# A change to a kernel

A Trainium2 kernel in raw Bass. Each change is traced through the code before it is run; then its result is given, and at the end why.

## The inputs

From the reference program:

~~~python
D_MODEL = 1024
BATCH = 1
SEQ = 256
DEPTH = 2
HEAD_DIM = 64
GROUP_W = D_MODEL // 4
MIX_W = 4 * GROUP_W
DIFF_HEADS = GROUP_W // HEAD_DIM
DIFF_QK_DIM = HEAD_DIM // 2
CONV_W = GROUP_W
CONV_KERNEL = 31
GMLP_HEADS = GROUP_W // HEAD_DIM
GMLP_W = GROUP_W
CHUNK = 128
FOX_HEADS = GROUP_W // HEAD_DIM
FOX_W = GROUP_W
D_FF = ((8 * D_MODEL // 3 + 127) // 128) * 128
Q_BLOCK = 128
N_MOD = 9
EPS = 1e-6
NEG_INF = -1e30
DIFF_Q0 = 0
DIFF_K0 = DIFF_Q0 + DIFF_HEADS * 2 * DIFF_QK_DIM
DIFF_V0 = DIFF_K0 + DIFF_HEADS * 2 * DIFF_QK_DIM
CONV0 = DIFF_V0 + DIFF_HEADS * HEAD_DIM
GMLP0 = CONV0 + 2 * CONV_W
FOX_Q0 = GMLP0 + 2 * GMLP_W
FOX_K0 = FOX_Q0 + FOX_W
FOX_V0 = FOX_K0 + FOX_W
FOX_F0 = FOX_V0 + FOX_W
IN_COLS = FOX_F0 + FOX_HEADS
DIL_GROUPS = ((128, 1), (512, 4), (2048, 16))
HEADS_PER_DIL_GROUP = 4
N_HEADS_A = HEADS_PER_DIL_GROUP * len(DIL_GROUPS)
N_HEADS_B = 6
N_HEADS_C = 6
N_HEADS = N_HEADS_A + N_HEADS_B + N_HEADS_C
MIX_WIDTH = N_HEADS * HEAD_DIM
def setup_inputs(seed=0):
    out = dict(first_inputs(seed))
    for name, value in second_inputs(seed + 1).items():
        if name != "x":
            out[name + "_2"] = value
    return out
def setup_inputs(seed=0):
    import zlib
    import numpy as np
    out = dict(_drawn_inputs(seed))
    spreads = {}
    factors = {'diff_qk_g': 7.763,
     'diff_out_g': 5.028,
     'conv_b': 7.022,
     'conv_norm_g': 5.49,
     'conv_norm_b': 8.0,
     'gmlp_norm_g': 8.0,
     'gmlp_norm_b': 8.0,
     'gmlp_bs': 3.074,
     'fox_qk_g': 8.0}
    for name, (base, spread) in spreads.items():
        noise = np.random.default_rng([zlib.crc32(name.encode()), seed]).standard_normal(out[name].shape)
        drawn = base * np.exp(spread * noise) if base else spread * noise
        out[name] = jnp.asarray(drawn.astype(out[name].dtype))
    for name, factor in factors.items():
        out[name] = (out[name] * factor).astype(out[name].dtype)
    return out
~~~

## The kernel

This version passes the check below. Parts that the changes do not touch are left out, as marked.

~~~python
from contextlib import ExitStack
import math
import numpy as np
import concourse.bass as bass
from concourse import mybir
F32 = mybir.dt.float32
F32R = mybir.dt.float32r
ALU = mybir.AluOpType
ACT = mybir.ActivationFunctionType
AX = mybir.AxisListType
P = 128
D = 1024
S = 256
L = 2
KT = D // P
# ... lines 16 to 24 left out
RING = 4
# ... lines 26 to 40 left out
    at, parts = {}, []
    def put(name, a):
        at[name] = sum(p.shape[1] for p in parts)
# ... lines 44 to 63 left out
        for half in (0, 8):
# ... lines 65 to 77 left out
    before = (k < q).astype(np.float32)
    before = np.concatenate([before[:P, :], before[P:, P:]], axis=1)
# ... lines 80 to 99 left out
        self.part, self.layer, self.count = "pre", None, {}
    def layers(self, block):
        for layer in range(L):
# ... lines 103 to 105 left out
        self.layer = None
# ... lines 107 to 113 left out
    def step(self, mark=None, sem=None, by=1):
        s = sem or self.own
        self.count[s.name] = self.count.get(s.name, 0) + by
        if mark:
            self.plan.marks[self.part, mark] = (s.name, self.part, self.count[s.name])
        return by
    def alias(self, mark, part, other):
        self.plan.marks[self.part, mark] = self.plan.marks[part, other]
# ... lines 122 to 124 left out
        return sum(self.old.totals.get((name, q), 0) for q in PARTS[:PARTS.index(part)]) + n
    def at(self, mark=None):
        if mark is None:
            return self._value(self.own.name, self.part, self.count.get(self.own.name, 0))
        if not self.old.marks:
            return 1
        for part in PARTS[PARTS.index(self.part)::-1]:
            if (part, mark) in self.old.marks:
                return self._value(*self.old.marks[part, mark])
        raise KeyError(mark)
    def _chunks(self, phase, n, one, two):
        layer = self.layer or 0
# ... lines 137 to 139 left out
    def freed(self, phase, i, before=False):
        return self._chunks(phase, (START[phase] + i) // RING + (1 if before else 2),
                            CHUNKS["one"] // RING, CHUNKS["two"] // RING)
    def arrived(self, phase, i):
        n = START[phase] + i
        y = 2 if phase in TWO else 0
        loads = n // RING + 1 + (y if phase in TWO and n >= START["y"] else 0)
        return 16 * self._chunks(phase, loads, CHUNKS["one"] // RING, CHUNKS["two"] // RING + y)
# ... lines 148 to 157 left out
FF_PARTS = ((0, 6), (6, 6), (12, 5), (17, 5))
DN_PARTS = ((0, 8), (8, 8), (16, 8), (24, 8))
assert sum(n for _, n in FF_PARTS) == FT
# ... lines 161 to 188 left out
def between_heads():
# ... lines 190 to 195 stand in the diff
    return (SPLIT_START[phase] + i) % 2
def k_tiles(phase, i):
    if phase in ("f1out", "f2out"):
        return FF_PARTS[i % 4]
    if phase == "dn":
        return DN_PARTS[i % 4]
    if phase[0] == "z" and i < 4:
        return 4 * (i % 2), 4
    return 0, 8
# ... lines 205 to 211 left out
        self.name, self.kind, self.maps, self.out_tile, self.half = name, kind, maps, out_tile, half
# ... lines 213 to 226 left out
def place_heads(heads):
    n = {"two banks": 0, "four banks": 0, "stick banks": 0, "tp": 0, "pb": 0, "ps": 0}
    banks = {"two banks": (2, 3), "four banks": (2, 3, 0, 1), "stick banks": (2, 3, 4, 5), "pb": (4, 5)}
    last = {}
    def take(kind, size, frees):
# ... lines 232 to 235 left out
        before = last.get((kind, i))
        last[kind, i] = frees
# ... lines 238 to 258 left out
def build(nc, dram, out, at, old):
    plan = Plan()
    with ExitStack() as ctx:
        def sb(name, *shape, dtype=F32):
            return ctx.enter_context(nc.sbuf_tensor(name, [P, *shape], dtype))
# ... lines 264 to 266 left out
        ring = sb("ring", RING, 8, 256)
# ... lines 268 to 274 stand in the diff
        mod = sb("mod", MOD_TILES)
        der = sb("der", 64)
        cond = sb("cond", KT)
        norm2 = sb("norm2", 40)
# ... lines 279 to 333 left out
        ident, ones = tab("ident"), tab("ones")
        norm_total, norm_rstd = bank[:, 4, 0:S], bank[:, 4, S:2 * S]
# ... lines 336 to 338 left out
        vector_done, pool_done = sem("vector_done"), sem("pool_done")
# ... lines 340 to 344 left out
        weights_in = [sem(f"weights_in_{i}") for i in range(RING)]
# ... lines 346 to 441 left out
            def ffn(s, w_in, w_out, layer):
                for p in range(PAIRS):
                    if s == "f1" and layer == 0 and p > 0:
                        next(params, None)
                    for r in range(2):
                        if s == "f1" and layer == p == 0:
                            if r == 0:
                                continue
                        if s == "f1" and layer == 0 and (p, r) == (1, 1):
                            sp.wait_ge(tensor_done, eng.at("first ada row 3"))
                        fill(s + "in", 2 * p + r, 8, chunk(w_in, layer, 0, 8, 256 * p + r * D_FF))
                    of = ada_chunk(s + "in", p, layer)
                    if of:
                        ada_fill(*of)
                for i in range(16):
                    of = ada_chunk(s + "out", i // 4, layer) if i % 4 == 0 else None
                    if of:
                        ada_fill(*of)
                    k0, nk = FF_PARTS[i % 4]
                    fill(s + "out", i, nk, chunk(w_out, layer, k0, nk, 256 * (i // 4)))
# ... lines 462 to 511 left out
        def _(pe):
            eng = Engine(pe, tensor_done, plan, old)
            mm = pe.matmul
# ... lines 515 to 528 left out
            def half_ready(phase, i, half):
                if half == 0:
                    pe.wait_ge(weights_split, eng.split_chunk(phase, i) + 1)
                else:
                    pe.wait_ge(weights_free[slot_of(phase, i)], eng.freed(phase, i))
            def product(phase, chunks, outs, token_major=False, free=(), first=None, part=(0, 1)):
                for by, mark in free:
                    pe.wait_ge(by, eng.at(mark))
                def cols(c):
                    return (slice(0, 256), slice(c * P, (c + 1) * P)) if token_major \
                        else (slice(c * P, (c + 1) * P), slice(0, S))
                for i in chunks:
                    q = split_slot(phase, i)
                    for half, (k0, n) in enumerate(halves(phase, i)):
# ... lines 543 to 555 stand in the diff
                                                             f"half used {phase} {i}", weights_used))
            def out_product(phase, chunks, x, outs, done, free, last_x):
                total = sum(k_tiles(phase, i)[1] for i in chunks)
                for i in chunks:
# ... lines 560 to 562 left out
                    for half, (k0, n) in enumerate(halves(phase, i)):
                        half_ready(phase, i, half)
                        for c in range(2):
# ... lines 566 to 568 left out
                            ws = slice(c * P, (c + 1) * P)
                            for k in range(n):
                                kx, kw = k_tiles(phase, i)[0] + k0 + k, half * 4 + k
# ... lines 572 to 578 left out
            def plain_product(phase, chunks, x, outs, done, parts=((0, KT),), free=()):
                total = sum(n for _, n in parts)
                for i, (k0, nk) in zip(chunks, parts):
                    s = slot_of(phase, i)
                    for c in range(2):
                        if i == chunks[0]:
                            for by, mark in free[c:c + 1]:
                                pe.wait_ge(by, eng.at(mark))
                        if c == 0:
                            pe.wait_ge(weights_in[s], eng.arrived(phase, i))
                        for k in range(nk):
                            last = mm(outs[c], ring[:, s, k, c * P:(c + 1) * P], x[:, k0 + k, :],
                                      start=(k0 + k == 0), stop=(k0 + k == total - 1))
                        if c == 1:
                            last.then_inc(weights_free[s], 1)
# ... lines 594 to 604 stand in the diff
                for j in range(4):
                    js = slice(j * P, (j + 1) * P)
                    last = mm(bank[:, 7, col + j:col + j + 1], ada_acc[:, n % 2, js], ones[:, 0:1], start=True, stop=True)
# ... lines 608 to 627 left out
            def ada_turn(c):
                pe.wait_ge(scalar_done, eng.at(f"ada row {c}"))
                col = ada_column(c)
# ... lines 631 to 640 left out
            for l in range(L):
                for j in range(4):
                    turn(bank[:, 6 * l, j * P:(j + 1) * P], rows_ws[:, l, j], f"ws turned {l}" if j == 3 else None)
            ada_turn(1)
            ada_reduce(0, 0)
# ... lines 646 to 652 stand in the diff
                        free = ((silu_done, f"{s} hi {p - 2}") if r else (parts_done, f"{s} gated {p - 2}"),)
                        product(s + "in", (2 * p + r,), (b[:, 0], b[:, 1]), first=s if p == r == 0 else None,
                                free=free if p >= 2 else ())
                    of = ada_chunk(s + "in", p - 1, layer)
                    if of:
                        ada_reduce(*of)
# ... lines 659 to 665 stand in the diff
                    if of:
                        ada_reduce(*of)
# ... lines 668 to 673 left out
            def scores(hd, q, k, maps=(0, 1)):
                for m, (qi, ki, _, _) in enumerate(hd.maps):
                    if m not in maps:
                        continue
                    sbk, free = hd.sb[m]
# ... lines 679 to 691 left out
            def turned(hd, q, k, tile):
# ... lines 693 to 701 left out
                for m in range(len(hd.pb)):
                    pb, free = hd.pb[m]
# ... lines 704 to 735 left out
            for layer in eng.layers("one"):
# ... lines 737 to 743 stand in the diff
                z_free = {"dv": (vector_done, "conv in"), "fq": (scalar_done, "conv gate"),
                          "fk": (vector_done, "dq scaled"), "fv": (vector_done, "dk scaled"),
                          "gu": (scalar_done, "dv copied"), "gv": (vector_done, "fq scaled")}
                def z_unit(i):
                    name, chunks, _, tm = Z_UNITS[i]
                    b = bank[:, i % 4].rearrange("p (c s) -> p c s", c=2)
                    product("z", chunks, (b[:, 0], b[:, 1]), token_major=tm,
                            first="z" if i == 0 else None,
                            free=(z_free[name],) if name in z_free else ())
                def group_sum(name, group, b):
                    pe.wait_ge(scalar_done, eng.at(f"{name} squares"))
# ... lines 755 to 787 left out
                def between(i, rest):
# ... lines 789 to 797 left out
                    if i == 6:
                        pe.wait_ge(scalar_done, eng.at("conv squares"))
# ... lines 800 to 809 left out
# ... lines 810 to 821 stand in the diff
                def z2_unit(p, part=(0, 1)):
                    _, chunks, _, tm = Z2_UNITS[p]
                    b = (bank[:, p % 4] if p < BEFORE_HEADS else bank[:, p % 2]).rearrange("p (c s) -> p c s", c=2)
# ... lines 825 to 831 stand in the diff
                        pe.wait_ge(vector_done, eng.at(f"rotated {ROTARY[n - 2]}"))
                    mm(bank[:, 5 + n % 2], tab("rotate"), raw[:, n % 2, :], start=True, stop=True) \
# ... lines 834 to 839 left out
                pe.wait_ge(scalar_done, eng.at("z2 out 14"))
# ... lines 841 to 869 left out
# ... lines 870 to 877 stand in the diff
                    product("up", (i,), (b[:, 0], b[:, 1]), first=None if i else "up",
                            free=((parts_done, f"up split {i - 4}"),) if i >= 4 else ())
# ... lines 880 to 886 stand in the diff
            for t in range(2):
                for k in range(KT):
                    pe.wait_ge(vector_done, eng.at(f"normed k final {k}"))
# ... lines 890 to 894 left out
        def _(act):
# ... lines 896 to 912 left out
            ahead = [0]
            def round_half(phase, i, half):
                r, q = slot_of(phase, i), split_slot(phase, i)
                k0, n = halves(phase, i)[half]
                act.wait_ge(weights_used, eng.split_chunk(phase, i) * 2 + half + 1)
                f(w_hi[:, q, half * 4:half * 4 + n], ring[:, r, k0:k0 + n], ACT.Copy).then_inc(weights_rounded, 1)
            def round_chunk(phase, i):
                act.wait_ge(weights_in[slot_of(phase, i)], eng.arrived(phase, i))
                for half in range(2):
                    round_half(phase, i, half)
            def round_to(phase, n):
                for i in range(ahead[0], n + 1):
                    round_chunk(phase, i)
                ahead[0] = max(ahead[0], n + 1)
# ... lines 927 to 943 stand in the diff
                        i = f(hn[:, k, :], normed[:, k % 2], ACT.Copy)
# ... lines 945 to 955 stand in the diff
                    act.wait_ge(weights_used, eng.at(f"used {s}in {2 * p}"))
                    if p >= 2:
                        act.wait_ge(vector_done, eng.at(f"{s} mult {p - 2}"))
                    f(act_tmp[:, j], bank[:, 2 * j], ACT.Silu).then_inc(silu_done, eng.step(f"{s} silu {p}", silu_done))
                    for i in (2 * p + 2, 2 * p + 3):
                        if i < 2 * PAIRS:
                            round_chunk(s + "in", i)
                        else:
                            round_chunk(s + "out", i - 2 * PAIRS)
# ... lines 965 to 972 stand in the diff
                f(qs[:, j], bank[:, b], ACT.Square).then_inc(scalar_done, eng.step(f"{name} squares"))
            def group_rstd(name, b, j, width, after=None):
                act.wait_ge(tensor_done, eng.at(f"{name} sum"))
# ... lines 976 to 1017 left out
            def attention(heads, tile, tt, between, after):
                for i in range(len(heads) + STEPS_AFTER):
# ... lines 1020 to 1022 left out
                    for j, hd in enumerate(heads):
                        if j + lag(heads, j) == i:
                            copies(hd, tile, tt)
                    after(i)
# ... lines 1027 to 1032 stand in the diff
            copy_row(3)
# ... lines 1034 to 1046 stand in the diff
                f(cg[:], bank[:, 1].rearrange("p (c s) -> p c s", c=2), ACT.Sigmoid) \
# ... lines 1048 to 1089 left out
                def between(i):
# ... lines 1091 to 1099 left out
                    if i == 7:
                        act.wait_ge(vector_done, eng.at("heads d0 1"))
                        f(qs[:, 0], od[:].rearrange("p a s -> p (a s)"), ACT.Square) \
                            .then_inc(scalar_done, eng.step("od squares"))
                    if i == 8:
# ... lines 1105 to 1107 left out
                        for j in range(2):
                            f(mix[:, 2 + j, :], cd[:, j, :], ACT.Silu,
                              bias=par[:, R_CONV_NB + j:R_CONV_NB + j + 1],
# ... lines 1111 to 1124 stand in the diff
                    b = bank[:, p % 4] if p < BEFORE_HEADS else bank[:, p % 2]
                    if i in ROTARY:
                        if p >= 2:
                            act.wait_ge(tensor_done, eng.at(f"rotary {ROTARY[p - 2]}"))
                        f(raw[:, p % 2], b, ACT.Copy).then_inc(scalar_done, eng.step(f"z2 out {i}"))
# ... lines 1130 to 1157 left out
                for i in range(4):
                    if i == 2:
                        act.wait_ge(scalar_done, eng.at("z2 out 29"))
# ... lines 1161 to 1169 stand in the diff
                        act.wait_ge(vector_done, eng.at(f"up squared {i - 2}"))
                    f(act_tmp[:, i % 2], bank[:, i % 4], ACT.Relu).then_inc(relu_done, eng.step(f"up relu {i}", relu_done))
                    if i < 14:
                        round_chunk("up", i + 2)
                    else:
                        round_chunk("dn", i - 14)
                    act.wait_ge(vector_done, eng.at(f"up squared {i}"))
                    f(up2[:, 2 * i:2 * i + 2, 0, :], bank[:, i % 4].rearrange("p (c s) -> p c s", c=2), ACT.Copy) \
# ... lines 1178 to 1184 stand in the diff
                    f(result_rows[:, t, 512 * j:512 * (j + 1)],
# ... lines 1186 to 1189 left out
        def _(dve):
            eng = Engine(dve, vector_done, plan, old)
            tt, ts, stt = dve.tensor_tensor, dve.tensor_scalar, dve.scalar_tensor_tensor
            def col(t, i):
                return t[:, i:i + 1]
# ... lines 1195 to 1208 left out
            def modulation(layer, first, last, summed):
                if summed == (0, 3):
                    dve.wait_ge(ada_reduced, 2)
                    dve.wait_ge(tensor_done, eng.at("first ada 3"))
                else:
                    dve.wait_ge(ada_reduced, ada_sums(*summed) + 1)
                at_ = MOD_TILES if first == 0 else first
# ... lines 1216 to 1231 stand in the diff
            dve.wait_ge(tensor_done, eng.at("rows turned"))
            for l in range(L):
# ... lines 1234 to 1237 left out
            dve.tensor_copy(norm2[:], bank[:, 5, 384:424]).then_inc(vector_done, eng.step("columns"))
            for l in range(L):
                dve.wait_ge(tensor_done, eng.at(f"ws turned {l}"))
# ... lines 1241 to 1247 left out
            def scale_norm(n, gains, shift=None):
                dve.wait_ge(vector_done, eng.at())
                dve.wait_ge(scalar_done, eng.at(f"rstd {n}"))
                for k in range(KT + 1):
                    if k < KT:
                        if k >= 2 and n != "final":
                            dve.wait_ge(vector_done, eng.at())
                        stt(result[:, k] if n == "final" else normed[:, k % 2], h[:, k, :], gains(k), norm_rstd,
                            ALU.mult, ALU.mult) \
                            .then_inc(vector_done, eng.step(f"normed k {n} {k}"))
                    if k and n != "final":
                        dve.wait_ge(scalar_done, eng.at(f"hi {n} {k - 1}"))
                        if shift is None:
                            i = tt(hn_lo[:, k - 1, :], normed[:, (k - 1) % 2], hn[:, k - 1, :], ALU.subtract)
                        else:
# ... lines 1263 to 1273 stand in the diff
                        modulation(layer, 64, 72, (layer, 17))
                    of = ada_chunk(s + "in", p, layer)
                    if of:
                        ada_sum(*of)
                    dve.wait_ge(silu_done, eng.at(f"{s} silu {p}"))
                    dve.wait_ge(weights_used, eng.at(f"used {s}in {2 * p + 1}"))
                    tt(bank[:, 2 * j], act_tmp[:, j], bank[:, 2 * j + 1], ALU.mult) \
                        .then_inc(vector_done, eng.step(f"{s} mult {p}"))
                    dve.wait_ge(silu_done, eng.at(f"{s} hi {p}"))
                    tt(gated[:, 2 * p:2 * p + 2, 1, :], bank[:, 2 * j].rearrange("p (c s) -> p c s", c=2),
                       gated[:, 2 * p:2 * p + 2, 0, :], ALU.subtract).then_inc(parts_done, eng.step(f"{s} gated {p}", parts_done))
                if s == "f1":
                    modulation(layer, 16, 48, (layer, 11))
                ts(der[:, 24:32], mod[:, gate_at:gate_at + 8], 0.5, None, ALU.mult) \
                    .then_inc(vector_done, eng.step())
                dve.wait_ge(vector_done, eng.at())
                for g in range(4):
# ... lines 1291 to 1306 stand in the diff
                    t, sp_ = tile[:, hd.tp[0][0]], tile[:, hd.tp[1][0]]
# ... lines 1308 to 1400 left out
                    filler(i)
# ... lines 1402 to 1416 stand in the diff
                gated_scale(16, 56, R_NORM_G + 16).then_inc(vector_done, eng.step())
# ... lines 1418 to 1420 left out
                ts(der[:, 32:36], tab("in32", 4), col(par, R_DQ), None, ALU.mult).then_inc(vector_done, eng.step())
                ts(der[:, 36:38], tab("in64_eighth", 2), col(par, R_FQ), None, ALU.mult) \
                    .then_inc(vector_done, eng.step())
                ts(der[:, 38:39], col(par, R_DO), lam_init[:, 1:2], None, ALU.mult).then_inc(vector_done, eng.step())
# ... lines 1425 to 1526 left out
                attention(HEADS_ONE, tile1,
# ... lines 1528 to 1555 stand in the diff
                    dve.wait_ge(tensor_done, eng.at(f"rotary {i}"))
# ... lines 1557 to 1562 left out
                    tt(rot[:, 0:t], rot[:, 0:t], sinb[:, 0:t], ALU.mult).then_inc(vector_done, eng.step())
# ... lines 1564 to 1574 left out
                    else:
                        k0 = 2 * (i - 6)
# ... lines 1577 to 1582 left out
                for i in range(4):
# ... lines 1584 to 1587 left out
                    for br in range(3):
                        if br == 2:
                            dve.wait_ge(weights_free[slot_of("y", i)], eng.freed("y", i))
                        b = bank[:, 3 * (i % 2) + br].rearrange("p (c s) -> p c s", c=2)
                        g = gates[:, 8 * br + 2 * i:8 * br + 2 * i + 2, :]
                        tt(t if br else dst, b, g, ALU.mult).then_inc(vector_done, eng.step())
                        dve.wait_ge(vector_done, eng.at())
                        if br:
                            tt(dst, dst, t, ALU.add) \
# ... lines 1597 to 1612 stand in the diff
                    dve.wait_ge(relu_done, eng.at(f"up relu {i}"))
                    tt(bank[:, i % 4], act_tmp[:, i % 2], bank[:, i % 4], ALU.mult) \
                        .then_inc(vector_done, eng.step(f"up squared {i}"))
                    dve.wait_ge(relu_done, eng.at(f"up hi {i}"))
                    two = slice(2 * i, 2 * i + 2)
# ... lines 1618 to 1635 stand in the diff
    return plan
# ... lines 1637 to 1639 left out
    table, at = constant_tables()
# ... lines 1641 to 1652 left out
~~~

## The check

Each version is built for the chip and then run in the instruction-level simulator with its race detector on. The run must end, and the outputs must be finite and agree with the reference within bounds. A version can fail by a data race, a semaphore race, a deadlock, NaN or inf, wrong values, a read of memory that it has not written, or a refusal by the build. The simulator fills memory that was never written with NaN and refuses most reads of bytes that still belong to an earlier tile.

## Change 1, to the kernel above

~~~diff
--- before.py
+++ after.py
@@ -190,6 +190,7 @@
     halves_ = iter([(p, half) for p in range(BEFORE_HEADS, 30) for half in range(2)])
     return [tuple(next(halves_) for _ in range(n)) for n in (3,) * 4 + (2,) * 7 + (1,) * 8]
 Z2_BETWEEN = between_heads()
+AFTER_F2, AFTER_DN = ("f1", "z2 0"), ("z2 1", "final")
 def slot_of(phase, i):
     return (START[phase] + i) % RING
 def split_slot(phase, i):
@@ -268,7 +269,7 @@
         w_hi, w_lo = sb("w_hi", 2, 8, 256, dtype=F32R), sb("w_lo", 2, 8, 256, dtype=F32R)
         h = sb("h", KT, S)
         hn, hn_lo = sb("hn", KT, S, dtype=F32R), sb("hn_lo", KT, S, dtype=F32R)
-        square, square_sum = sb("square", S), sb("square_sum", S)
+        square, square_sum = sb("square", 2, S), sb("square_sum", S)
         rstd = sb("rstd", S)
         n_const = dram["constants"].shape[1]
         const = sb("const", n_const)
@@ -543,13 +544,20 @@
                         if half not in part:
                             continue
                         half_ready(phase, i, half)
-                        steps = [(c, k) for k in range(n) for c in range(2)] if first \
-                            else [(c, k) for c in range(2) for k in range(n)]
-                        for c, k in steps:
+                        for k in range(n if first else 0):
+                            kx, kw = k_tiles(phase, i)[0] + k0 + k, half * 4 + k
+                            pe.wait_ge(scalar_done, eng.at(f"hi {first} {kx}"))
+                            for c in range(2):
+                                ws = cols(c)[0]
+                                mm(outs[c], w_hi[:, q, kw, ws], hn[:, kx], start=kx == 0 and c == 0, stop=False)
+                                mm(outs[c], w_lo[:, q, kw, ws], hn[:, kx], start=False, stop=False)
+                            pe.wait_ge(vector_done, eng.at(f"split {first} {kx}"))
+                            for c in range(2):
+                                last = mm(outs[c], w_hi[:, q, kw, cols(c)[0]], hn_lo[:, kx],
+                                          start=False, stop=kx == KT - 1 and c == 1)
+                        for c, k in [] if first else [(c, k) for c in range(2) for k in range(n)]:
                             ws, xs = cols(c)
                             kx, kw = k_tiles(phase, i)[0] + k0 + k, half * 4 + k
-                            if first and c == 0:
-                                pe.wait_ge(vector_done, eng.at(f"split {first} {kx}"))
                             last = terms(outs[c], w_hi[:, q, kw, ws], w_lo[:, q, kw, ws], hn[:, kx, xs],
                                          hn_lo[:, kx, xs], token_major, kx == 0 and c == 0, kx == KT - 1 and c == 1)
                         last.then_inc(weights_used, eng.step(f"used {phase} {i}" if half else
@@ -594,11 +602,12 @@
                         elif i == chunks[-1]:
                             last.then_inc(tensor_done, eng.step(done))
             def norm_sum(n):
-                pe.wait_ge(vector_done, eng.at(f"seven {n}"))
+                pe.wait_ge(vector_done, eng.at(f"added {n} 5"))
                 mm(norm_total, ones, square_sum[:], start=True, stop=False)
-                pe.wait_ge(vector_done, eng.at(f"h {n}"))
-                mm(norm_total, ones, square[:], start=False, stop=True) \
-                    .then_inc(tensor_done, eng.step(f"sum {n}"))
+                for k in (6, 7):
+                    pe.wait_ge(scalar_done, eng.at(f"square {n} {k}"))
+                    last = mm(norm_total, ones, square[:, k % 2], start=False, stop=(k == 7))
+                last.then_inc(tensor_done, eng.step(f"sum {n}"))
             def ada_reduce(layer, c):
                 n, col = ada_sums(layer, c), ada_column(c)
                 pe.wait_ge(ada_summed, n + 1)
@@ -646,7 +655,7 @@
             ada_product(3, ((3, 4), (4, 4)))
             ada_reduce(0, 2)
             ada_turn(3)
-            def ffn(s, layer):
+            def ffn(s, layer, following):
                 for p in range(PAIRS):
                     for r in range(2):
                         b = bank[:, 2 * (p % 2) + r].rearrange("p (c s) -> p c s", c=2)
@@ -659,7 +668,7 @@
                 for g in range(4):
                     out_product(s + "out", tuple(range(4 * g, 4 * g + 4)), gated,
                                 (bank[:, out_bank(g, 0), 0:S], bank[:, out_bank(g, 1), 0:S]), f"{s} out {g}",
-                                ((vector_done, f"{s} squares {2 * g - 4}"), (vector_done, f"{s} squares {2 * g - 3}"))
+                                ((vector_done, f"h {following} {2 * g - 4}"), (vector_done, f"h {following} {2 * g - 3}"))
                                 if g >= 2 else ((parts_done, f"{s} gated {PAIRS - 2}"),) if g == 0 else (),
                                 f"{s} gated {PAIRS - 1}" if g == 0 else None)
                     of = ada_chunk(s + "out", g, layer)
@@ -737,7 +746,7 @@
                 par = par_all[:, layer]
                 if layer:
                     norm_sum("f1")
-                ffn("f1", layer)
+                ffn("f1", layer, "z")
                 norm_sum("z")
                 if layer == 0:
                     pe.wait_ge(params_in, 16 * n_params_total)
@@ -810,12 +819,12 @@
                 pe.wait_ge(scalar_done, eng.at("conv done"))
                 for i in range(4):
                     plain_product("o", (i,), mix, (bank[:, 2 * (i % 2), 0:S], bank[:, 2 * (i % 2) + 1, 0:S]), f"o {i}",
-                                  free=((vector_done, f"h o {2 * i - 4}"), (vector_done, f"h o {2 * i - 3}"))
+                                  free=((vector_done, f"h f2 {2 * i - 4}"), (vector_done, f"h f2 {2 * i - 3}"))
                                   if i >= 2 else ())
                 norm_sum("f2")
-                ffn("f2", layer)
+                ffn("f2", layer, AFTER_F2[layer])
             for layer in eng.layers("two"):
-                norm_sum("z2")
+                norm_sum(f"z2 {layer}")
                 def freed_by(p):
                     i = Z2_UNITS[p][0]
                     return (vector_done, f"by cos {i}") if i in ROTARY else (scalar_done, f"z2 out {i}")
@@ -825,7 +834,7 @@
                     before = p - (4 if p <= BEFORE_HEADS else 2)
                     product("z2", chunks, (b[:, 0], b[:, 1]), token_major=tm, part=part,
                             free=(freed_by(before),) if before >= 0 and 0 in part else (),
-                            first="z2" if p == 0 else None)
+                            first=f"z2 {layer}" if p == 0 else None)
                 def rotate(n):
                     pe.wait_ge(scalar_done, eng.at(f"z2 out {ROTARY[n]}"))
                     if n >= 2:
@@ -870,8 +879,8 @@
                 pe.wait_ge(vector_done, eng.at("merged 3"))
                 for i in range(4):
                     plain_product("wo", (i,), merged, (bank[:, 2 * (i % 2), 0:S], bank[:, 2 * (i % 2) + 1, 0:S]),
-                                  f"wo {i}", free=((vector_done, f"h wo {2 * i - 4}"),
-                                                   (vector_done, f"h wo {2 * i - 3}")) if i >= 2 else ())
+                                  f"wo {i}", free=((vector_done, f"h up {2 * i - 4}"),
+                                                   (vector_done, f"h up {2 * i - 3}")) if i >= 2 else ())
                 norm_sum("up")
                 for i in range(16):
                     b = bank[:, i % 4].rearrange("p (c s) -> p c s", c=2)
@@ -880,7 +889,7 @@
                 for g in range(4):
                     out_product("dn", tuple(range(4 * g, 4 * g + 4)), up2,
                                 (bank[:, 2 * (g % 2), 0:S], bank[:, 2 * (g % 2) + 1, 0:S]), f"dn out {g}",
-                                ((vector_done, f"dn squares {2 * g - 4}"), (vector_done, f"dn squares {2 * g - 3}"))
+                                ((vector_done, f"h {AFTER_DN[layer]} {2 * g - 4}"), (vector_done, f"h {AFTER_DN[layer]} {2 * g - 3}"))
                                 if g >= 2 else ((parts_done, "up split 13"),) if g == 0 else (),
                                 "up split 15" if g == 0 else None)
             norm_sum("final")
@@ -927,17 +936,21 @@
             def functions(name):
                 act.preload_act_table_set(name)
             ln_exp = "natural_log_exp_and_others"
+            def take_squares(n, ks):
+                for k in ks:
+                    act.wait_ge(vector_done, eng.at(f"h {n} {k}"))
+                    if k >= 3:
+                        act.wait_ge(vector_done, eng.at(f"added {n} {k - 2}"))
+                    f(square[:, k % 2] if k else norm_rstd, h[:, k], ACT.Square) \
+                        .then_inc(scalar_done, eng.step(f"square {n} {k}"))
             def norm_root(n):
-                functions(ln_exp)
                 act.wait_ge(tensor_done, eng.at(f"sum {n}"))
                 f(rstd[:], norm_total, ACT.Ln, bias=eps, scale=1.0 / D).then_inc(scalar_done, eng.step())
                 act.wait_ge(scalar_done, eng.at())
                 f(norm_rstd, rstd[:], ACT.Exp, scale=-0.5).then_inc(scalar_done, eng.step(f"rstd {n}"))
-            def norm(n, shift=None, begun=False):
+            def norm(n, phase, shift=None, begun=False, late=()):
                 if not begun:
                     norm_root(n)
-                if n == "final":
-                    return
                 for k in range(KT):
                     act.wait_ge(vector_done, eng.at(f"normed k {n} {k}"))
                     if shift is None:
@@ -945,11 +958,22 @@
                     else:
                         i = f(hn[:, k, :], normed[:, k % 2], ACT.Identity, bias=mod[:, shift + k:shift + k + 1])
                     i.then_inc(scalar_done, eng.step(f"hi {n} {k}"))
-                    if begun and k == 4:
-                        act.wait_ge(weights_in[1], eng.arrived("f1in", 1))
-                    if begun and k in (4, 7):
-                        round_half("f1in", 1, k // 7)
-            def ffn(s):
+                    for at_k, half in late:
+                        if k == at_k:
+                            if half == 0:
+                                act.wait_ge(weights_in[slot_of(phase, 1)], eng.arrived(phase, 1))
+                            round_half(phase, 1, half)
+            def squares_and_norm(n, phase, shift=None):
+                round_chunk(phase, 0)
+                act.wait_ge(weights_in[slot_of(phase, 1)], eng.arrived(phase, 1))
+                round_half(phase, 1, 0)
+                take_squares(n, (6, 7))
+                if phase[0] == "z":
+                    round_half(phase, 1, 1)
+                    norm(n, phase, shift)
+                else:
+                    norm(n, phase, shift, late=((4, 1),))
+            def ffn(s, following):
                 functions("silu_and_others")
                 for p in range(PAIRS):
                     j = p % 2
@@ -965,8 +989,11 @@
                     act.wait_ge(vector_done, eng.at(f"{s} mult {p}"))
                     f(gated[:, 2 * p:2 * p + 2, 0, :], bank[:, 2 * j].rearrange("p (c s) -> p c s", c=2), ACT.Copy) \
                         .then_inc(silu_done, eng.step(f"{s} hi {p}", silu_done))
+                functions(ln_exp)
                 for i in range(2, 16):
                     round_chunk(s + "out", i)
+                    if i in (5, 9, 13):
+                        take_squares(following, (i // 2 - 2, i // 2 - 1))
             def squares(name, b, j, i):
                 round_to("z", i + 1)
                 act.wait_ge(weights_used, eng.at(f"used z {i}"))
@@ -1027,6 +1054,7 @@
             def copy_row(c):
                 act.wait_ge(tensor_done, eng.at(f"first ada row {c}"))
                 f(ada_row[:, c // 2], bank[0:1, 1, :], ACT.Copy).then_inc(scalar_done, eng.step(f"ada row {c}"))
+            functions(ln_exp)
             norm_root("f1")
             copy_row(1)
             round_chunk("f1in", 0)
@@ -1034,13 +1062,12 @@
             for layer in eng.layers("one"):
                 par = par_all[:, layer]
                 if layer:
-                    ahead[0] = 0
-                    round_to("f1in", 1)
-                norm("f1", 0, begun=not layer)
-                ffn("f1")
-                ahead[0] = 0
-                round_to("z", 1)
-                norm("z", 24)
+                    squares_and_norm("f1", "f1in", 0)
+                else:
+                    norm("f1", "f1in", 0, begun=True, late=((4, 0), (7, 1)))
+                ffn("f1", "z")
+                squares_and_norm("z", "z", 24)
+                ahead[0] = 2
                 round_to("z", 4)
                 functions("sigmoid_and_others")
                 act.wait_ge(weights_used, eng.at("used z 3"))
@@ -1111,14 +1138,17 @@
                               scale=par[:, R_CONV_G + j:R_CONV_G + j + 1]) \
                                 .then_inc(scalar_done, eng.step("conv done" if j else None))
                 attention(HEADS_ONE, tile1, turned1, lambda i: None, between)
-                ahead[0] = 0
-                round_to("f2in", 1)
-                norm("f2", 48)
-                ffn("f2")
+                functions(ln_exp)
+                take_squares("f2", (0, 1))
+                round_chunk("f2in", 0)
+                take_squares("f2", (2, 3))
+                round_chunk("f2in", 1)
+                take_squares("f2", (4, 5, 6, 7))
+                norm("f2", "f2in", 48)
+                ffn("f2", AFTER_F2[layer])
             for layer in eng.layers("two"):
-                ahead[0] = 0
-                round_to("z2", 1)
-                norm("z2")
+                squares_and_norm(f"z2 {layer}", "z2")
+                ahead[0] = 2
                 def copy_out(p):
                     i, chunks, _, _ = Z2_UNITS[p]
                     act.wait_ge(weights_used, eng.at(f"used z2 {chunks[-1]}"))
@@ -1161,9 +1191,13 @@
                     for br in range(3):
                         g = gates[:, 8 * br + 2 * i:8 * br + 2 * i + 2, :]
                         f(g, g, ACT.Sigmoid).then_inc(scalar_done, eng.step(f"gate {i}" if br == 2 else None))
-                ahead[0] = 0
-                round_to("up", 1)
-                norm("up")
+                functions(ln_exp)
+                take_squares("up", (0, 1))
+                round_chunk("up", 0)
+                take_squares("up", (2, 3))
+                round_chunk("up", 1)
+                take_squares("up", (4, 5, 6, 7))
+                norm("up", "up")
                 for i in range(16):
                     act.wait_ge(weights_used, eng.at(f"used up {i}"))
                     if i >= 2:
@@ -1178,7 +1212,10 @@
                         .then_inc(relu_done, eng.step(f"up hi {i}", relu_done))
                 for i in range(2, 16):
                     round_chunk("dn", i)
-            norm("final")
+                    if i in (5, 9, 13):
+                        take_squares(AFTER_DN[layer], (i // 2 - 2, i // 2 - 1))
+            take_squares("final", (6, 7))
+            norm_root("final")
             for t in range(2):
                 for j in range(2):
                     act.wait_ge(tensor_done, eng.at(f"result turned {t} {j}"))
@@ -1216,16 +1253,13 @@
                 tt(mod[:, first:last], bank[:, 7, at_:at_ + last - first], par_all[:, layer, first:last], ALU.add) \
                     .then_inc(vector_done, eng.step())
                 dve.wait_ge(vector_done, eng.at())
-            def add_last_square(mark=None):
-                dve.wait_ge(vector_done, eng.at())
-                tt(square_sum[:], square_sum[:], square[:], ALU.add).then_inc(vector_done, eng.step(mark))
-            def take_square(hk, mark):
-                dve.wait_ge(vector_done, eng.at())
-                tt(square[:], hk, hk, ALU.mult).then_inc(vector_done, eng.step(mark))
-            def no_squares():
-                dve.memset(square[:], 0.0).then_inc(vector_done, eng.step())
-                dve.memset(square_sum[:], 0.0).then_inc(vector_done, eng.step())
-            no_squares()
+            def add_squares(n, g):
+                for k in (2 * g, 2 * g + 1):
+                    dve.wait_ge(vector_done, eng.at())
+                    dve.wait_ge(scalar_done, eng.at(f"square {n} {k}"))
+                    if k:
+                        tt(norm_rstd if k < 5 else square_sum[:], square[:, k % 2], norm_rstd, ALU.add) \
+                            .then_inc(vector_done, eng.step(f"added {n} {k}"))
             dve.wait_ge(scalar_done, eng.at("x"))
             dve.wait_ge(first_ada_in[0], 16)
             partial_sum(0, first_ada[0], bank[:, 2])
@@ -1263,11 +1297,10 @@
                             i = stt(hn_lo[:, k - 1, :], normed[:, (k - 1) % 2], col(mod, shift + k - 1),
                                     hn[:, k - 1, :], ALU.add, ALU.subtract)
                         i.then_inc(vector_done, eng.step(f"split {n} {k - 1}"))
-                no_squares()
             def gated_scale(dst, scale_at, gain_at):
                 return stt(der[:, dst:dst + 8], mod[:, scale_at:scale_at + 8], 1.0,
                            par[:, gain_at:gain_at + 8], ALU.add, ALU.mult)
-            def ffn(s, gate_at, layer):
+            def ffn(s, gate_at, layer, following):
                 for p in range(PAIRS):
                     j = p % 2
                     if (s, p) == ("f2", 3):
@@ -1291,16 +1324,16 @@
                     of = ada_chunk(s + "out", g, layer)
                     if of:
                         ada_sum(*of)
+                    if g:
+                        add_squares(following, g - 1)
                     for c in range(2):
                         k = 2 * g + c
-                        add_last_square(f"{s} added {k}")
                         if c == 0:
                             dve.wait_ge(tensor_done, eng.at(f"{s} out {g}"))
                         else:
                             dve.wait_ge(weights_used, eng.at(f"used {s}out {4 * g + 3}"))
                         stt(h[:, k], bank[:, out_bank(g, c), 0:S], col(der, 24 + k), h[:, k], ALU.mult, ALU.add) \
-                            .then_inc(vector_done, eng.step(f"{s} h {k}"))
-                        take_square(h[:, k], f"{s} squares {k}")
+                            .then_inc(vector_done, eng.step(f"h {following} {k}"))
             def maxima(hd, tile, maps=(0, 1, 2)):
                 st = stat[:, hd.u % 4]
                 if hd.kind == "stick":
@@ -1402,15 +1435,11 @@
             for layer in eng.layers("one"):
                 par = par_all[:, layer]
                 if layer:
-                    eng.alias("seven f1", "one0", "f2 added 7")
-                    eng.alias("h f1", "one0", "f2 squares 7")
                     dve.wait_ge(vector_done, eng.at())
                 modulation(layer, 0, 16, (layer, 3))
                 gated_scale(0, 8, R_NORM_G).then_inc(vector_done, eng.step())
                 scale_norm("f1", lambda k: col(der, k), 0)
-                ffn("f1", 16, layer)
-                eng.alias("seven z", f"one{layer}", "f1 added 7")
-                eng.alias("h z", f"one{layer}", "f1 squares 7")
+                ffn("f1", 16, layer, "z")
                 dve.wait_ge(vector_done, eng.at())
                 modulation(layer, 48, 64, (layer, 15))
                 gated_scale(8, 32, R_NORM_G + 8).then_inc(vector_done, eng.step())
@@ -1528,28 +1557,25 @@
                           lambda hd: od[:, hd.out_tile, :] if hd.kind == "diff" else mix[:, 6 + hd.out_tile, :],
                           between)
                 for i in range(4):
+                    if i:
+                        add_squares("f2", i - 1)
                     for c in range(2):
                         k = 2 * i + c
-                        add_last_square("seven f2" if k == KT - 1 else None)
                         if c == 0:
                             dve.wait_ge(tensor_done, eng.at(f"o {i}"))
                         else:
                             dve.wait_ge(weights_free[slot_of("o", i)], eng.freed("o", i))
                         stt(h[:, k, :], bank[:, 2 * (i % 2) + c, 0:S], col(mod, 40 + k), h[:, k, :],
-                            ALU.mult, ALU.add).then_inc(vector_done, eng.step(f"h o {k}"))
-                        take_square(h[:, k, :], "h f2" if k == KT - 1 else None)
+                            ALU.mult, ALU.add).then_inc(vector_done, eng.step(f"h f2 {k}"))
                 dve.wait_ge(vector_done, eng.at())
                 scale_norm("f2", lambda k: col(der, 16 + k), 48)
-                ffn("f2", 64, layer)
+                ffn("f2", 64, layer, AFTER_F2[layer])
             for layer in eng.layers("two"):
                 if layer == 0:
                     for dst, src in ((ident_r, "ident"), (unseen, "before_neg")):
                         dve.tensor_copy(dst[:], tab(src)).then_inc(vector_done, eng.step("unseen in parts"))
-                before = (f"two{layer - 1}", "dn") if layer else (f"one{L - 1}", "f2")
-                eng.alias("seven z2", before[0], f"{before[1]} added 7")
-                eng.alias("h z2", before[0], f"{before[1]} squares 7")
-                dve.wait_ge(vector_done, eng.at())
-                scale_norm("z2", lambda k: col(norm2, 8 * layer + k))
+                dve.wait_ge(vector_done, eng.at())
+                scale_norm(f"z2 {layer}", lambda k: col(norm2, 8 * layer + k))
                 cosb = tab("cos", S).rearrange("p (o s) -> p o s", o=1).to_broadcast([P, 2, S])
                 sinb = tab("sin", S).rearrange("p (o s) -> p o s", o=1).to_broadcast([P, 2, S])
                 for n, i in enumerate(ROTARY):
@@ -1597,16 +1623,16 @@
                                 .then_inc(vector_done, eng.step(f"merged {i}" if br == 2 else None))
                             dve.wait_ge(vector_done, eng.at())
                 for i in range(4):
+                    if i:
+                        add_squares("up", i - 1)
                     for c in range(2):
                         k = 2 * i + c
-                        add_last_square("seven up" if k == KT - 1 else None)
                         if c == 0:
                             dve.wait_ge(tensor_done, eng.at(f"wo {i}"))
                         else:
                             dve.wait_ge(weights_free[slot_of("wo", i)], eng.freed("wo", i))
                         tt(h[:, k, :], bank[:, 2 * (i % 2) + c, 0:S], h[:, k, :], ALU.add) \
-                            .then_inc(vector_done, eng.step(f"h wo {k}"))
-                        take_square(h[:, k, :], "h up" if k == KT - 1 else None)
+                            .then_inc(vector_done, eng.step(f"h up {k}"))
                 dve.wait_ge(vector_done, eng.at())
                 scale_norm("up", lambda k: col(norm2, 16 + 8 * layer + k))
                 for i in range(16):
@@ -1618,18 +1644,16 @@
                     tt(up2[:, two, 1, :], bank[:, i % 4].rearrange("p (c s) -> p c s", c=2), up2[:, two, 0, :],
                        ALU.subtract).then_inc(parts_done, eng.step(f"up split {i}", parts_done))
                 for g in range(4):
+                    if g:
+                        add_squares(AFTER_DN[layer], g - 1)
                     for c in range(2):
                         k = 2 * g + c
-                        add_last_square(f"dn added {k}")
                         if c == 0:
                             dve.wait_ge(tensor_done, eng.at(f"dn out {g}"))
                         else:
                             dve.wait_ge(weights_used, eng.at(f"used dn {4 * g + 3}"))
                         tt(h[:, k], bank[:, 2 * (g % 2) + c, 0:S], h[:, k], ALU.add) \
-                            .then_inc(vector_done, eng.step(f"dn h {k}"))
-                        take_square(h[:, k], f"dn squares {k}")
-            eng.alias("seven final", f"two{L - 1}", "dn added 7")
-            eng.alias("h final", f"two{L - 1}", "dn squares 7")
+                            .then_inc(vector_done, eng.step(f"h {AFTER_DN[layer]} {k}"))
             dve.wait_ge(vector_done, eng.at())
             scale_norm("final", lambda k: col(norm2, 32 + k))
             eng._close()
~~~

### Trace

1. Hunks in diff order.
 - `AFTER_F2`, `AFTER_DN`: names of the norm that follows `f2` and `dn`.
 - `square`: [P,S] becomes [P,2,S], 1 KiB more per partition.
 - PE `product`: with `first`, waits `hi` before the hn products and `split` before the hn_lo products.
 - PE `norm_sum`: waits `added n 5`, then `square n 6` and `square n 7`; three matmuls into bank 4.
 - PE bank-free marks become `h {following} k`; norm `z2` becomes `z2 {layer}`.
 - ACT: new `take_squares`, `squares_and_norm`, `late`; table preloads move; squares sit between weight roundings in ffn, o, wo, dn.
 - DVE: `no_squares`, `take_square`, `add_last_square` and the aliases go; `add_squares` comes, accumulating in `norm_rstd` (bank 4) and `square_sum`.

2. Is the sum complete? ACT writes square 0 to `norm_rstd` and squares 1..7 to `square[:, k%2]`. DVE calls `add_squares(n, g - 1)` for g = 1,2,3, so k = 0..5. For k = 0 there is no add. k = 1..4 do `norm_rstd = square[k%2] + norm_rstd`; k = 5 writes `square_sum[:]`. PE adds `square_sum`, then slots 0 (k=6) and 1 (k=7), with `stop=(k == 7)`. All eight squares are counted once, and nothing relies on a zeroed buffer, so dropping the memsets costs nothing here.

3. Are the operands legal? The add has one SBUF and one PSUM input and an fp32 output; the Trainium skill's PSUM page allows one PSUM tensor input and 4-byte writes. ACT `Square` from SBUF to PSUM in fp32 is allowed likewise. The matmuls take `square[:, k % 2]` as a [P,S] view. Legal.

4. Can a square slot be overwritten early? k=1 and k=2 reuse slots last read by the previous `norm_sum`; ACT passed `eng.at(f"sum {n}")` in that norm's root. k=3 waits `added n 1` (slot 1), k=4 `added n 2`, k=5 `added n 3`, k=6 `added n 4`, k=7 `added n 5`. Each names the reader of its slot. The line `if k >= 3` closes it.

5. Is `norm_rstd` safe in bank 4? Square 0 waits `h n 0`, a DVE instruction after every DVE read of the former rstd. The add for k=1 waits `square n 0` and `square n 1`; each later add waits `dve.wait_ge(vector_done, eng.at())`. PE writes `norm_total` in the same bank only after `added n 5`, the last read of the running sum. ACT's Ln and Exp follow `sum n`, so the running sum is dead when rstd lands. `start=True` clears bits, not data, and no matmul accumulates onto `norm_rstd`.

6. Do other bank 4 users overlap? `pb` and stick heads use banks 4 and 5; the heads of block one precede `o`, since `mix` needs their results, and those of block two precede `y` and `wo`. `y` reads banks `3 * (i % 2) + br`, bank 4 among them, but PE waits `merged 3` before `wo`, and `h up 0` follows in DVE order. `up` and `dn` use banks 0..3. `out_bank` is left out; g=0 waits `gated {PAIRS - 2}`, which is what a bank of the ffn's 0..3 would need, so nothing printed puts it on bank 4.

7. ffn output loop: does ACT wait on itself through DVE or PE? First trip: chunks 2..5 are rounded; with two split slots, chunk 5 needs chunk 3 used, so PE group 0 is done and `h 0`, `h 1` can run without any square. ACT takes 0 and 1. DVE g=1 adds them and then makes `h 2`, `h 3`. PE g=1 has no free wait; g=2 waits `h 0`, `h 1`. Middle: after chunk 9, squares 2 and 3; square 3 needs `added 1`, done at g=1. After chunk 13, squares 4 and 5 need `added 2`, `added 3`, done at the start of g=2. PE g=3 waits `h 2`, `h 3`. DVE g=3 adds 4 and 5 and makes `h 6`, `h 7`. `ada_sum` stands before `add_squares` in each trip, so PE's `ada_reduce` for g is not held by that trip's squares. No cycle. `dn` has the same indices.

8. `squares_and_norm`: can rounding next-phase chunks before squares 6 and 7 block them? Chunk 0 needs old chunk 14's split slot and ring chunk 12's slot; chunk 1 half 0 needs old chunk 15 half 0. PE computes these without a norm sum. `z` and `z2` round half 1 before the norm; unit 0 there spans chunks 0 and 1 with four k tiles each. Rounding order stays chunk 0 halves 0, 1, chunk 1 halves 0, 1. `ahead[0] = 2` then continues at chunk 2.

9. `o` to f2: ACT takes squares 0,1, rounds f2in 0, takes 2,3, rounds f2in 1, takes 4..7. f2in 0 needs the ring slot released by `o 0`, f2in 1 that of `o 1`, taking the ring to run `o` then f2in; both free before `o 2` is needed. Square 3 needs `added f2 1` (DVE i=1), square 5 `added f2 3` (i=2), square 7 `added f2 5` (i=3). PE `o 2` waits `h f2 0` and `h f2 1`, produced in DVE i=0. `wo`/`up` runs alike. Closed.

10. Do marks resolve across parts? `at` searches backwards. `h f1 6` and `added f1 5`, asked in one1, were set in one0, because layer 1's f2 is followed by `z2 0`. `h z2 0 *` is set in one1 and asked in two0; `h z2 1 *` set in two0, asked in two1. `square f1 6` is set by ACT in one1 and asked by PE in one1. Layer 0's f1 sum is made in `pre`, in left-out lines. The per-layer z2 name keeps two0's own `h z2 1` marks from being mistaken for its input. Hidden users of the old names cannot be checked.

11. New `first` product: for kx=0, c=0 `start=True` clears the bank's bits; c=1 shares the bank and overwrites under clear bits, the rule the skill's PSUM page gives for a shared bank. Three terms run per (k,c); stop comes at kx=7, c=1. hn is read after `hi`, hn_lo after `split`. The new loop does not swap the operands for `token_major`. Both appear feature-major; the unit tables themselves are left out.

12. Does losing `split` or `h n` waits expose a bank or hn? Except in layer 0's f1, whose sum is made in `pre`, PE passed `square n 7` before the first product, and ACT passed `h n 7`, so all DVE bank reads are covered transitively. Next-norm hn writes follow `normed k`, which follows rstd and so `sum n`, behind all earlier matmuls; the skill states matmuls complete in order. ACT's reads of `h` precede `rstd n`, which DVE awaits before later rewriting `h`.

13. Removed DVE waits: the ffn gate `der` still has its own wait before the g loop; `o` reads `mod` columns 40.. after `modulation` waited. Tables: ln_exp is preloaded before f1, at ffn's end, before f2 and before up; the code from up through dn uses Relu, Copy and Square, which by the skill appear as filler functions or, for Square, were not confirmed for that set by name. The preload names the set for Ln and Exp, which remains in force at `norm_root`. The 1 KiB growth is small.

14. Forecast: no fault was met. The riskiest access is the running sum in `norm_rstd`, in the same bank as `norm_total`; `pe.wait_ge(vector_done, eng.at(f"added {n} 5"))` closes it. Residual risk lies in left-out lines: old mark names, uses of `square`, and `out_bank`. The version should pass.

Verdict before the run: it passes the check (chance of passing: 86 in 100).

### Result

The version passed the check. It also gave the right result on a Trainium2 chip.

## Why change 1 passed

A near version deadlocked:

~~~text
DeadlockException: Deadlock detected!
simulate(): machine quiescent with 37 timeline(s) still parked — deadlock:
  core 0 I-1570: parked on SemWait { wait: SyncWait { sync_type: semaphore, id: 108, ant_name: Some("weights_rounded"), wait_mode: sem_ge_imm, wait_value: Some(180), wait_reg: None }, receive_overhead_ns: 35 }
  core 0 I-19148: parked on SemWait { wait: SyncWait { sync_type: semaphore, id: 102, ant_name: Some("vector_done"), wait_mode: sem_ge_imm, wait_value: Some(868), wait_reg: None }, receive_overhead_ns: 4 }
[cut]
~~~

From that version to this one (the hunks that bear on the fault; 10 others are left out):

~~~diff
--- before.py
+++ after.py
@@ -191,4 +191,5 @@
     return [tuple(next(halves_) for _ in range(n)) for n in (3,) * 4 + (2,) * 7 + (1,) * 8]
 Z2_BETWEEN = between_heads()
+AFTER_F2, AFTER_DN = ("f1", "z2 0"), ("z2 1", "final")
 def slot_of(phase, i):
     return (START[phase] + i) % RING
@@ -819,10 +820,10 @@
                 for i in range(4):
                     plain_product("o", (i,), mix, (bank[:, 2 * (i % 2), 0:S], bank[:, 2 * (i % 2) + 1, 0:S]), f"o {i}",
-                                  free=((vector_done, f"h o {2 * i - 4}"), (vector_done, f"h o {2 * i - 3}"))
+                                  free=((vector_done, f"h f2 {2 * i - 4}"), (vector_done, f"h f2 {2 * i - 3}"))
                                   if i >= 2 else ())
                 norm_sum("f2")
-                ffn("f2", layer)
+                ffn("f2", layer, AFTER_F2[layer])
             for layer in eng.layers("two"):
-                norm_sum("z2")
+                norm_sum(f"z2 {layer}")
                 def freed_by(p):
                     i = Z2_UNITS[p][0]
@@ -936,7 +937,7 @@
                 act.preload_act_table_set(name)
             ln_exp = "natural_log_exp_and_others"
-            def take_squares(n, h_mark, ks):
+            def take_squares(n, ks):
                 for k in ks:
-                    act.wait_ge(vector_done, eng.at(f"{h_mark} {k}"))
+                    act.wait_ge(vector_done, eng.at(f"h {n} {k}"))
                     if k >= 3:
                         act.wait_ge(vector_done, eng.at(f"added {n} {k - 2}"))
@@ -963,9 +964,9 @@
                                 act.wait_ge(weights_in[slot_of(phase, 1)], eng.arrived(phase, 1))
                             round_half(phase, 1, half)
-            def squares_and_norm(n, h_mark, phase, shift=None):
+            def squares_and_norm(n, phase, shift=None):
                 round_chunk(phase, 0)
                 act.wait_ge(weights_in[slot_of(phase, 1)], eng.arrived(phase, 1))
                 round_half(phase, 1, 0)
-                take_squares(n, h_mark, (6, 7))
+                take_squares(n, (6, 7))
                 if phase[0] == "z":
                     round_half(phase, 1, 1)
@@ -993,5 +994,5 @@
                     round_chunk(s + "out", i)
                     if i in (5, 9, 13):
-                        take_squares(following, f"{s} h", (i // 2 - 2, i // 2 - 1))
+                        take_squares(following, (i // 2 - 2, i // 2 - 1))
             def squares(name, b, j, i):
                 round_to("z", i + 1)
@@ -1062,9 +1063,9 @@
                 par = par_all[:, layer]
                 if layer:
-                    squares_and_norm("f1", "f2 h", "f1in", 0)
+                    squares_and_norm("f1", "f1in", 0)
                 else:
                     norm("f1", "f1in", 0, begun=True, late=((4, 0), (7, 1)))
                 ffn("f1", "z")
-                squares_and_norm("z", "f1 h", "z", 24)
+                squares_and_norm("z", "z", 24)
                 ahead[0] = 2
                 round_to("z", 4)
@@ -1139,13 +1140,13 @@
                 attention(HEADS_ONE, tile1, turned1, lambda i: None, between)
                 functions(ln_exp)
-                take_squares("f2", "h o", (0, 1))
+                take_squares("f2", (0, 1))
                 round_chunk("f2in", 0)
-                take_squares("f2", "h o", (2, 3))
+                take_squares("f2", (2, 3))
                 round_chunk("f2in", 1)
-                take_squares("f2", "h o", (4, 5, 6, 7))
+                take_squares("f2", (4, 5, 6, 7))
                 norm("f2", "f2in", 48)
-                ffn("f2", "z2" if layer + 1 == L else "f1")
+                ffn("f2", AFTER_F2[layer])
             for layer in eng.layers("two"):
-                squares_and_norm("z2", "dn h" if layer else "f2 h", "z2")
+                squares_and_norm(f"z2 {layer}", "z2")
                 ahead[0] = 2
                 def copy_out(p):
@@ -1210,10 +1211,9 @@
                     f(up2[:, 2 * i:2 * i + 2, 0, :], bank[:, i % 4].rearrange("p (c s) -> p c s", c=2), ACT.Copy) \
                         .then_inc(relu_done, eng.step(f"up hi {i}", relu_done))
-                following = "z2" if layer + 1 < L else "final"
                 for i in range(2, 16):
                     round_chunk("dn", i)
                     if i in (5, 9, 13):
-                        take_squares(following, "dn h", (i // 2 - 2, i // 2 - 1))
-            take_squares("final", "dn h", (6, 7))
+                        take_squares(AFTER_DN[layer], (i // 2 - 2, i // 2 - 1))
+            take_squares("final", (6, 7))
             norm_root("final")
             for t in range(2):
@@ -1334,5 +1334,5 @@
                             dve.wait_ge(weights_used, eng.at(f"used {s}out {4 * g + 3}"))
                         stt(h[:, k], bank[:, out_bank(g, c), 0:S], col(der, 24 + k), h[:, k], ALU.mult, ALU.add) \
-                            .then_inc(vector_done, eng.step(f"{s} h {k}"))
+                            .then_inc(vector_done, eng.step(f"h {following} {k}"))
             def maxima(hd, tile, maps=(0, 1, 2)):
                 st = stat[:, hd.u % 4]
@@ -1646,5 +1646,5 @@
                 for g in range(4):
                     if g:
-                        add_squares("z2" if layer + 1 < L else "final", g - 1)
+                        add_squares(AFTER_DN[layer], g - 1)
                     for c in range(2):
                         k = 2 * g + c
@@ -1654,5 +1654,5 @@
                             dve.wait_ge(weights_used, eng.at(f"used dn {4 * g + 3}"))
                         tt(h[:, k], bank[:, 2 * (g % 2) + c, 0:S], h[:, k], ALU.add) \
-                            .then_inc(vector_done, eng.step(f"dn h {k}"))
+                            .then_inc(vector_done, eng.step(f"h {AFTER_DN[layer]} {k}"))
             dve.wait_ge(vector_done, eng.at())
             scale_norm("final", lambda k: col(norm2, 32 + k))
~~~

The easy place to break is a mark read in one part and set again later in that part. The code's `at` searches `PARTS[PARTS.index(self.part)::-1]`, so the current part's own mark wins over an earlier one.

In the near version, one1 begins with `squares_and_norm("f1", "f2 h", "f1in", 0)`. `eng.at("f2 h 6")` there finds one1's own f2 mark, not one0's. ACT would wait for an h that DVE makes only after the f1 norm, which needs ACT. In this version `take_squares` waits `f"h {n} {k}"`. `AFTER_F2` gives "f1" in one0 and "z2 0" in one1, so `h f1 6` exists in one0 alone.

The near message fits: waits on `weights_rounded` 180 and `vector_done` 868. With two halves per chunk, 180 is the second half of the 90th chunk. Two ffns take 76 chunks, z likely 12 (its table is left out), and f1in chunk 1 is the 90th. For f1in that half is rounded by `round_half(phase, 1, half)` inside `norm`, under `late=((4, 1),)`, and so only after the blocked squares. That the 868 wait is `f2 h 6` is likely; the message does not name it.

The same collision stood further on: two0 set `added z2 5` for two1 while `norm_sum("z2")` asked for its own. That later stall is not run; `f"z2 {layer}"` and `AFTER_DN` remove it.

The trace in hindsight. The forecast was right. Step 10 decided it: it follows the backward search and sees why the per-layer z2 name and the f1 marks of one0 resolve as intended. Steps 2, 4 and 7 recount correctly: eight squares, slot k % 2 released by `added n k-2`, squares taken after chunks 5, 9 and 13. Step 14 ranks the bank 4 sum as riskiest, though the near run broke on mark names; step 10 covers those. Step 6 on `out_bank`, step 11 on the unit tables and step 13 on Square in the preloaded set rested on left-out lines or a guess. The pass settles the unseen mark names and `out_bank` for the simulator; the right result reported from the chip separately supports the Square table there.

To carry over. When a change renames or drops marks that this `at` resolves backwards from the current part, check for each wait that crosses parts whether the reading part sets the same name again later.
